# A change to a kernel

A Trainium2 kernel in Tile. Each change is traced through the code before it is run; then its result is given, and at the end why.

## The inputs

From the reference program:

~~~python
D_MODEL = 1024
BATCH = 1
SEQ = 512
DEPTH = 2
N_EVEN = (DEPTH + 1) // 2
N_ODD = DEPTH // 2
RMS_EPS = 1e-6
MLA_HEADS = 8
MLA_NOPE = 64
MLA_ROPE = 32
MLA_V = 64
Q_LORA = 384
KV_LORA = 256
ROPE_BASE = 10000.0
Q_BLOCK = 128
MLA_OUT = MLA_HEADS * MLA_V
MLA_COLS = Q_LORA + KV_LORA + MLA_ROPE
RWKV_HEAD = 64
RWKV_DIM = D_MODEL // 2
RWKV_HEADS = RWKV_DIM // RWKV_HEAD
DECAY_LORA = 64
AAA_LORA = 64
GATE_LORA = 128
RWKV_GN_EPS = RWKV_HEAD * 1e-5
RWKV_COLS = 3 * RWKV_DIM + DECAY_LORA + AAA_LORA + GATE_LORA
IN_EVEN = MLA_COLS + RWKV_COLS
MIX_EVEN = MLA_OUT + RWKV_DIM
HG_K = 128
HG_HEADS = D_MODEL // HG_K
HG_V = D_MODEL // HG_HEADS
HG_QK_DIM = HG_HEADS * HG_K
HG_V_DIM = HG_HEADS * HG_V
HG_CHUNK = 32
IN_ODD = 2 * HG_QK_DIM + 2 * HG_V_DIM
FFN_HIDDEN = -(-8 * D_MODEL // (3 * 256)) * 256
kernel_name = 'hybrid_mla_rwkv7_hgrn2_adaln'
_first_inputs = setup_inputs
~~~

The reference program's inputs, by name, type and shape:

~~~text
x: float32 [1, 512, 1024]
c: float32 [1, 1024]
positions: int32 [1, 512]
ada_w: float32 [2, 1024, 6144]
ada_b: float32 [2, 6144]
norm_mix: float32 [2, 1024]
norm_ffn: float32 [2, 1024]
w_in_even: float32 [1, 1024, 2464]
mla_q_norm: float32 [1, 384]
mla_w_uq: float32 [1, 384, 768]
mla_kv_norm: float32 [1, 256]
mla_w_ukv: float32 [1, 256, 1024]
rwkv_mu: float32 [1, 1792]
rwkv_w0: float32 [1, 512]
rwkv_w2: float32 [1, 64, 512]
rwkv_a0: float32 [1, 512]
rwkv_a2: float32 [1, 64, 512]
rwkv_g2: float32 [1, 128, 512]
rwkv_k_k: float32 [1, 512]
rwkv_k_a: float32 [1, 512]
rwkv_r_k: float32 [1, 8, 64]
rwkv_ln_w: float32 [1, 512]
rwkv_ln_b: float32 [1, 512]
w_out_even: float32 [1, 1024, 1024]
w_in_odd: float32 [1, 1024, 4096]
hg_lb_logits: float32 [2, 1024]
hg_out_norm: float32 [1, 128]
w_out_odd: float32 [1, 1024, 1024]
ffn_w_gate: float32 [2, 1024, 2816]
ffn_w_up: float32 [2, 1024, 2816]
ffn_w_down: float32 [2, 2816, 1024]
final_norm: float32 [1024]
~~~

## The kernel

This version passes the check below. Parts that the changes do not touch are left out, as marked.

~~~python
from contextlib import ExitStack
import numpy as np
import concourse.bass as bass
import concourse.tile as tile
from concourse import mybir
F32 = mybir.dt.float32
F32R = mybir.dt.float32r
I32 = mybir.dt.int32
U8 = mybir.dt.uint8
AF = mybir.ActivationFunctionType
ALU = mybir.AluOpType
AX = mybir.AxisListType
PSUM = bass.MemoryType.PSUM
P = 128
T = 512
D = 1024
KT = 8
NB = 4
HID = 2816
HT = 22
C_DEC = float(np.exp(-0.5))
EPS = 1e-6
SCALE = 96.0 ** -0.5
NEG = -3.0e38
TWO_PI = 6.283185307179586
PI2_A = 6.28125
MAGIC = 12582912.0
def _cut(v, bits):
    m, e = np.frexp(v)
    return float(np.ldexp(np.floor(m * 2.0 ** bits), e - bits))
PI2_B = _cut(TWO_PI - PI2_A, 11)
PI2_C = float(np.float32(TWO_PI - PI2_A - PI2_B))
INV_FREQ = np.array([
    1.0, 0.5623413324356079, 0.3162277638912201, 0.17782793939113617, 0.10000000149011612,
    0.05623412877321243, 0.03162277862429619, 0.017782794311642647, 0.009999999776482582,
    0.005623413249850273, 0.003162277862429619, 0.0017782794311642647, 0.0010000000474974513,
    0.000562341301701963, 0.0003162277862429619, 0.00017782794020604342], np.float32)
class Cols:
    def __init__(self):
        self.at, self.n = {}, 0
    def add(self, name, n):
        self.at[name] = (self.n, n)
        self.n += n
PRM = Cols()
for _n, _k in (("ada_b", 96), ("norm_mix", 16), ("norm_ffn", 16), ("final_norm", 8),
               ("q_norm", 3), ("kv_norm", 2), ("mu", 14), ("w0", 4), ("a0", 4), ("k_k", 4),
               ("k_a", 4), ("r_k", 4), ("ln_b", 4), ("lb", 16), ("out_norm", 1)):
    PRM.add(_n, _k)
CST = Cols()
for _n, _k in (("ident", 128), ("causal", 512), ("B2", 2), ("invf", 1), ("phase", 1)):
    CST.add(_n, _k)
MSK = Cols()
for _n, _k in (("rw", 256), ("hg", 320), ("diag", 128)):
    MSK.add(_n, _k)
def _const_arrays():
# ... lines 56 to 58 left out
    def put(a, cols, name, v):
        o, n = cols.at[name]
        a[:, o:o + n] = v
    put(c, CST, "ident", np.eye(P))
    put(c, CST, "causal", np.where(np.arange(T)[None] <= i[:, None] + 3 * P, 0.0, NEG))
    e = (i[:64, None] % 32 == i[None] % 32).astype(np.float32)
    put(c, CST, "B2", np.stack([i < 64, i >= 64], 1))
    f = np.concatenate([INV_FREQ, INV_FREQ, -INV_FREQ, INV_FREQ])
    put(c, CST, "invf", np.concatenate([f, f])[:, None])
    ph = np.concatenate([np.full(32, np.pi / 2), np.zeros(32)])
    put(c, CST, "phase", np.concatenate([ph, ph])[:, None])
    s, t = i[:, None] % 64, i[None] % 64
    even = np.where(i[None] < 64, s <= t, s < t)
    odd = np.where(i[None] < 64, s < t, s <= t)
    put(m, MSK, "rw", np.concatenate([even, odd], 1))
    s = i[:, None]
    lv = []
    for b in (1, 2, 4, 8, 16):
        tr = i[(i // b) % 2 == 1][None]
        lv.append((s // b + 1 == tr // b) & ((s // b) % 2 == 0))
    put(m, MSK, "hg", np.concatenate(lv, 1))
    put(m, MSK, "diag", np.eye(P))
    return c, m, e
def _build(tc, I, out, dbg=None):
    nc = tc.nc
    with ExitStack() as ctx:
        _body(ctx, tc, nc, I, out, dbg or {})
def _body(ctx, tc, nc, I, out, dbg):
    V, S_, G, TE = nc.vector, nc.scalar, nc.gpsimd, nc.tensor
    cnt = [0]
    def nm(s):
        cnt[0] += 1
        return f"{s}_{cnt[0]}"
    def pools(stack, *specs, space=None):
        def make(bufs, n=T, dt=F32):
            tag = nm("p")
            kw = {"space": space} if space else {}
            pool = stack.enter_context(tc.tile_pool(name=tag, bufs=bufs, **kw))
            return lambda d=None: pool.tile([P, n], d or dt, tag=tag, name=nm("t"))
        return [make(*sp) if isinstance(sp, tuple) else make(sp) for sp in specs]
    cp = ctx.enter_context(tc.tile_pool(name="cp", bufs=1))
    WR, WH, WL = pools(ctx, (2, 1024), (2, 1024, F32R), (2, 1024, F32R))
    tp = ctx.enter_context(tc.tile_pool(name="tp", bufs=8))
    X_, = pools(ctx, 8)
    TB = {1: 4, 2: 4, 4: 12, 8: 12}
    def t_(n, dt=F32):
        return tp.tile([P, n], dt, tag=f"t{n}", name=nm("t"), bufs=TB[n])
    def dump(name, ap):
        if name in dbg:
            nc.sync.dma_start(out=dbg[name], in_=ap)
    def load(pool, name, n, dt=F32):
        t = pool.tile([P, n], dt, name="c_" + name)
        nc.sync.dma_start(out=t, in_=I[name])
        return t
    prm = load(cp, "prm", PRM.n)
    xT = [X_() for _ in range(KT)]
    for k in range(KT):
        nc.sync.dma_start(out=xT[k], in_=I["xT"][k])
    cst = load(cp, "cst", CST.n)
    ones = cp.tile([P, 1], F32, name="ones")
    V.memset(ones, 1.0)
    msk = cp.tile([P, MSK.n], U8, name="msk")
    def pr(name, j=0, n=1):
        o, _ = PRM.at[name]
        return prm[:, o + j:o + j + n]
    def cs_(name):
        o, n = CST.at[name]
        return cst[:, o:o + n]
    def mk(name, j=0, n=None):
        o, w = MSK.at[name]
        return msk[:, o + j:o + j + (n or w)]
    ident = cs_("ident")
    blk = lambda b: slice(b * P, (b + 1) * P)
    c4 = lambda t: t.rearrange("p (c t) -> p c t", c=4)
    c8 = lambda t: t.rearrange("p (c t) -> p c t", c=8)
    def split(raw, hi, lo, n=T, eng=None):
        S_.copy(hi[:, :n], raw[:, :n])
        (eng or V).tensor_tensor(out=lo[:, :n], in0=raw[:, :n], in1=hi[:, :n].bitcast(F32), op=ALU.subtract)
    def wload(ap, n, eng=None):
        raw = WR()
        nc.sync.dma_start(out=raw[:, :n], in_=ap)
        hi, lo = WH(), WL()
        split(raw, hi, lo, n, eng)
        return hi, lo
    def mm3(ps, w, offs, xs, first=True, last=True):
        n = len(offs)
        hi, lo = w
        for q, o in enumerate(offs):
            xh, xl = xs[q]
            a, b = hi[:, o:o + P], lo[:, o:o + P]
            TE.matmul(ps, a, xh, start=first and q == 0, stop=False)
            TE.matmul(ps, b, xh, start=False, stop=False)
            TE.matmul(ps, a, xl, start=False, stop=last and q == n - 1)
    OFF = [k * P for k in range(KT)]
    def dense(PA, ap, xs):
        w = wload(ap, len(xs) * P)
        ps = PA()
        mm3(ps, w, OFF[:len(xs)], xs)
        return ps
    def rsqrt(src, n, mul, add, cap=None):
        v = t_(n)
        V.tensor_scalar(out=v, in0=src, scalar1=mul, scalar2=add, op0=ALU.mult, op1=ALU.add)
        i = t_(n, I32)
        V.tensor_single_scalar(out=i, in_=v.bitcast(I32), scalar=1, op=ALU.logical_shift_right)
        y = t_(n, I32)
        V.tensor_scalar(out=y, in0=i, scalar1=-1.0, scalar2=float(0x5F3759DF), op0=ALU.mult, op1=ALU.add)
        y = y.bitcast(F32)
        for _ in range(3):
            a = t_(n)
            V.scalar_tensor_tensor(out=a, in0=y, scalar=-0.5, in1=y, op0=ALU.mult, op1=ALU.mult)
            V.tensor_tensor(out=a, in0=a, in1=v, op=ALU.mult)
            z = t_(n)
            V.scalar_tensor_tensor(out=z, in0=a, scalar=1.5, in1=y, op0=ALU.add, op1=ALU.mult)
            y = z
        if cap is not None:
            V.tensor_single_scalar(out=y, in_=y, scalar=cap, op=ALU.min)
        return y
    def transpose4(ps, src):
        for b in range(NB):
            TE.transpose(ps[:, blk(b)], src[:, blk(b)], ident)
    def rms_bc(tiles, n, alloc, PB):
        acc = None
        for x in tiles:
            sq = alloc()
            S_.activation(sq, x, AF.Square)
            if acc is None:
                acc = sq
            else:
                V.tensor_tensor(out=acc, in0=acc, in1=sq, op=ALU.add)
        ps = PB()
        for b in range(NB):
            TE.matmul(ps[:, b:b + 1], acc[:, blk(b)], ones, start=b == 0, stop=b == NB - 1)
        y = rsqrt(ps[:, :NB], NB, 1.0 / n, EPS)
        e = alloc()
        V.tensor_copy(c4(e), y.unsqueeze(2).to_broadcast([P, NB, P]))
        ps = PB()
        transpose4(ps, e)
        return ps
    cond = cp.tile([P, D], F32, name="cond")
    nc.sync.dma_start(out=cond, in_=I["c"])
    S_.activation(cond, cond, AF.Silu)
    mods = [cp.tile([P, 48], F32, name=f"mod{l}") for l in range(2)]
    gA = [[cp.tile([P, KT], F32, name=f"gA{l}{s}") for s in range(2)] for l in range(2)]
    def ada(l, j, alloc):
# ... lines 203 to 213 left out
        V.scalar_tensor_tensor(out=mods[l][:, j:j + 1], in0=a[:, 0:1], scalar=a[:, 1:2],
                               in1=pr("ada_b", 48 * l + j), op0=ALU.add, op1=ALU.add)
        for s, name, o in ((0, "norm_mix", 8), (1, "norm_ffn", 32)):
            if o <= j < o + 8:
                V.scalar_tensor_tensor(out=gA[l][s][:, j - o:j - o + 1], in0=mods[l][:, j:j + 1], scalar=1.0,
                                       in1=pr(name, 8 * l + j - o), op0=ALU.add, op1=ALU.mult)
    def mod_tile(l, s, k, rb, M_, H_):
        sh = 24 * s + k
        u = M_()
        V.scalar_tensor_tensor(out=u, in0=xT[k], scalar=gA[l][s][:, k:k + 1], in1=rb, op0=ALU.mult, op1=ALU.mult)
        b = mods[l][:, sh:sh + 1]
        hi, lo = H_(), H_()
        S_.activation(hi, u, AF.Identity, bias=b)
        V.scalar_tensor_tensor(out=lo, in0=u, scalar=b, in1=hi.bitcast(F32), op0=ALU.add, op1=ALU.subtract)
        return hi, lo
    def norm_h(l, s, M_, H_, PB):
        rb = rms_bc(xT, D, M_, PB)
        return [mod_tile(l, s, k, rb, M_, H_) for k in range(KT)]
    def residual(ps, k, gate):
        V.scalar_tensor_tensor(out=xT[k], in0=ps, scalar=gate, in1=xT[k], op0=ALU.mult, op1=ALU.add)
    def ffn(l, extra=()):
        with ExitStack() as st:
            H_, A_, M_, AD = pools(st, (16, T, F32R), (22, T, F32R), 8, (4, 1024))
            PA, PB = pools(st, 6, 2, space=PSUM)
            todo = list(extra)
            def more(n):
                for _ in range(n):
                    if todo:
                        ada(*todo.pop(0), AD)
# ... lines 243 to 263 left out
    with ExitStack() as l0:
        RP, M_ = pools(l0, 21, 20)
        HR = lambda: M_(F32R)
        AB, = pools(l0, (1, 8 * 1024))
        lp = l0.enter_context(tc.tile_pool(name="lp", bufs=1))
        yh = [None] * KT
        pairs = [None] * 4
        e_all = lp.tile([P, 32], F32, name="e_all")
        bon = lp.tile([P, 32], F32, name="bon")
        bon3 = bon.rearrange("p (b h) -> p b h", b=4)
        trig = lp.tile([P, T], F32, name="trig")
# ... lines 275 to 278 left out
        SCA, = pools(l0, (1, 1024))
        with ExitStack() as ph:
            RT, = pools(ph, 9)
            pp = ph.enter_context(tc.tile_pool(name="pp", bufs=1))
            omu = pp.tile([P, 14], F32, name="omu")
            V.tensor_scalar(out=omu, in0=pr("mu", 0, 14), scalar1=-1.0, scalar2=1.0, op0=ALU.mult, op1=ALU.add)
            oka = pp.tile([P, 4], F32, name="oka")
            V.tensor_scalar(out=oka, in0=pr("k_a", 0, 4), scalar1=-1.0, scalar2=1.0, op0=ALU.mult, op1=ALU.add)
            G.memset(A_all, 0.0)
            rst = pp.tile([P, T], F32, name="rst")
            G.memset(rst, 1.0)
            G.memset(c8(rst)[:, :, 0:1], 0.0)
            def shifted(j, ps, alloc):
                o = alloc()
                S_.activation(o, ps, AF.Copy, scale=omu[:, j:j + 1])
                V.scalar_tensor_tensor(out=o[:, 1:], in0=ps[:, :T - 1], scalar=pr("mu", j), in1=o[:, 1:],
                                       op0=ALU.mult, op1=ALU.add)
                return o
            hs = []
            with ExitStack() as st:
                PA, PP = pools(st, 6, 2, space=PSUM)
# ... lines 300 to 309 left out
            PS, PT, PO = pools(l0, 2, 1, 1, space=PSUM)
            PP, PA = pools(ph, 1, 3, space=PSUM)
# ... lines 312 to 318 left out
            def rw_prep(p, d, wa):
# ... lines 320 to 323 left out
                S_.activation(sw, zw, AF.Sigmoid, bias=pr("w0", p))
                za = PO()
                TE.matmul(za, w2a2[64:128, blk(p)], wa[64:128], start=True, stop=True)
                a = RT()
                S_.activation(a, za, AF.Sigmoid, bias=pr("a0", p))
                cs = RT()
                S_.activation(cs, k, AF.Square, scale=pr("k_k", p))
                ss = PP()
                for b in range(NB):
                    TE.matmul(ss[:, 2 * b:2 * b + 2], cs[:, blk(b)], cs_("B2"), start=b == 0, stop=b == NB - 1)
                ri = rsqrt(ss[:, :8], 8, 1.0, 0.0, cap=1e12)
                V.tensor_copy(c8(cs), ri.unsqueeze(2).to_broadcast([P, 8, 64]))
                yield
                rb = PP()
                transpose4(rb, cs)
                kk = RT()
                V.scalar_tensor_tensor(out=kk, in0=k, scalar=pr("k_k", p), in1=rb, op0=ALU.mult, op1=ALU.mult)
                pi = RT()
                V.tensor_tensor_scan(pi, rst, sw, 0.0, ALU.mult, ALU.add)
                mid = t_(8)
                V.tensor_copy(mid.unsqueeze(2), c8(pi)[:, :, 31:32])
                V.tensor_tensor(out=c8(pi), in0=c8(pi), in1=mid.unsqueeze(2).to_broadcast([P, 8, 64]),
                                op=ALU.subtract)
                pw = sw
                S_.activation(pw, pi, AF.Exp, scale=-C_DEC)
                S_.activation(pi, pi, AF.Exp, scale=C_DEC)
                pm, pn = t_(8), t_(8)
                S_.activation(pm, mid, AF.Exp, scale=C_DEC)
                S_.activation(pn, mid, AF.Exp, scale=-C_DEC)
                V.tensor_tensor(out=e_all[:, 8 * p:8 * p + 7].unsqueeze(2), in0=c8(pw)[:, 0:7, 63:64],
                                in1=pn[:, 1:8].unsqueeze(2), op=ALU.mult)
                k2 = cs
                V.tensor_scalar(out=k2, in0=a, scalar1=pr("k_a", p), scalar2=oka[:, p:p + 1],
                                op0=ALU.mult, op1=ALU.add)
                V.tensor_tensor(out=k2, in0=k2, in1=k, op=ALU.mult)
                rk = k
                V.scalar_tensor_tensor(out=rk, in0=r, scalar=pr("r_k", p), in1=k2, op0=ALU.mult, op1=ALU.mult)
                yield
                bp = PP()
                for b in range(NB):
                    TE.matmul(bp[:, 2 * b:2 * b + 2], rk[:, blk(b)], cs_("B2"), start=b == 0, stop=b == NB - 1)
                V.tensor_copy(bon3[:, :, 2 * p:2 * p + 2], bp[:, :8].rearrange("p (b h) -> p b h", b=4))
                ar, bk = [RP(), RP()], [RP(), RP()]
                g2v = lambda t, q: t[:, 256 * q:256 * q + 256].rearrange("p (g t) -> p g t", g=2)
                g4v = lambda t, q: t[:, 256 * q:256 * q + 256].rearrange("p (g w t) -> p g w t", g=2, w=2)
                inner = lambda t: t.rearrange("p (g x) -> p g x", g=2)[:, :, 64:192]
                inner4 = lambda t: t.rearrange("p (g w t) -> p g w t", g=2, w=4)[:, :, 1:3, :]
                outer = lambda t: t.rearrange("p (g w t) -> p g w t", g=2, w=4)[:, :, 0:4:3, :]
                for q in range(2):
                    V.tensor_tensor(out=inner(ar[q])[:, :, 1:], in0=g2v(kk, q)[:, :, 1:],
                                    in1=g2v(pw, q)[:, :, :P - 1], op=ALU.mult)
                    V.tensor_tensor(out=inner4(ar[q])[:, :, :, 0:1], in0=g4v(kk, q)[:, :, :, 0:1],
                                    in1=pm[:, 4 * q:4 * q + 4].rearrange("p (g w) -> p g w", g=2).unsqueeze(3),
                                    op=ALU.mult)
                    V.tensor_tensor(out=outer(ar[q]), in0=g4v(r, q), in1=g4v(pw, q), op=ALU.mult)
                V.scalar_tensor_tensor(out=kk, in0=kk, scalar=-1.0, in1=a, op0=ALU.mult, op1=ALU.mult)
                for q in range(2):
                    V.tensor_tensor(out=inner(bk[q]), in0=g2v(kk, q), in1=g2v(pi, q), op=ALU.mult)
                    V.tensor_tensor(out=outer(bk[q]), in0=g4v(k2, q), in1=g4v(pi, q), op=ALU.mult)
                pairs[p] = dict(ar=ar, bk=bk, v=v)
            sc = SCA()
            sc5 = sc.rearrange("p (j g h) -> p g h j", j=32, g=4)
            def a_mats(p):
                for hp in range(2):
                    rows = slice(64 * hp, 64 * hp + 64)
                    for w in range(2):
                        ps = PS()
                        for g in range(4):
                            c = 2 * g + w
                            TE.matmul(ps[:, blk(g)], chunk(pairs[p]["bk"], c)[rows], chunk(pairs[p]["ar"], c)[rows],
                                      start=g == 0, stop=g == 3)
                        dst = A5[:, hp, :, w, p]
                        V.copy_predicated(dst, mk("rw", P * w, P).unsqueeze(1).to_broadcast([P, 4, P]), c4(ps))
                        o = 64 - 64 * w
                        for b in range(2):
                            rr = slice(o + 32 * b, o + 32 * b + 32)
                            S_.copy(sc5[rr, :, 4 * hp + p], dst[rr, :, o + 32 * b:o + 32 * b + 32])
            proj = lambda j, alloc: pre[j] if j < 6 else shifted(j, dense(PA, I["win0"][j - 6], hs), alloc)
            wa = proj(0, RT)
            S_.activation(wa[0:64], wa[0:64], AF.Tanh)
            todo = iter(())
            for p in range(4):
                d = {}
                d["k"] = proj(2 + 3 * p, X_)
                next(todo, None)
                d["r"] = proj(3 + 3 * p, X_)
                for _ in todo:
                    pass
# ... lines 412 to 422 left out
        with ExitStack() as ph:
            RM, = pools(ph, 4)
            Rm = []
            with ExitStack() as st:
                SC, GS = pools(st, (2, 1024), (2, 256))
                tmp_, = pools(st, (3, 1024))
                PG, = pools(st, 2, space=PSUM)
# ... lines 430 to 433 left out
                def at(t, row, col, *dims):
                    return bass.AP(tensor=t.tensor, offset=t.offset + 32 * row + col,
                                   ap=[list(t.ap[0])] + [list(d) for d in dims])
                for s in range(15):
# ... lines 438 to 488 left out
            with ExitStack() as st:
                XS, YS, YN, UV, BN, GT = pools(st, 2, 2, 2, 4, 2, 1)
                PX, PU, PT_ = pools(st, 2, 1, 1, space=PSUM)
# ... lines 492 to 497 left out
                def natural(g):
                    ps = PT_()
                    for p in range(4):
                        TE.transpose(ps[:, blk(p)], pairs[p]["v"][:, blk(g)], ident)
                    ev, od = UV(), UV()
                    S_.copy(ev[0:64], ps[0:64])
                    S_.copy(od[64:128], ps[64:128])
                    G.memset(ev[64:128], 0.0)
                    G.memset(od[0:64], 0.0)
                    return ev, od
# ... lines 508 to 551 left out
                def finish(c, uv, xy, yo, ys):
                    yrow = slice(yo, yo + 64)
                    for h in range(8):
                        TE.matmul(xy[yrow, h64(h)], A4[c][:, h % 2, h // 2, yrow], uv[:, h64(h)],
                                  start=c == 0 and h == 0, stop=h == 7, tile_position=(0, yo))
                    S_.copy(ys[yrow], xy[yrow])
                def group_norm(g, ys, ev, od):
# ... lines 559 to 565 left out
                    var = t_(8)
                    V.tensor_reduce(out=var, in_=c8(sq), axis=AX.X, op=ALU.add)
                    rs = rsqrt(var, 8, 1.0 / 64, 64e-5)
                    V.tensor_tensor(out=c8(ys), in0=c8(ys), in1=b8(rs), op=ALU.mult)
                    G.tensor_tensor(out=ys, in0=ys, in1=lnw, op=ALU.mult)
                    for rows, src in ((slice(0, 64), ev), (slice(64, 128), od)):
                        G.tensor_tensor(out=c8(sq)[rows], in0=c8(src)[rows],
                                        in1=bon3[rows, g, :].unsqueeze(2).to_broadcast([64, 8, 64]), op=ALU.mult)
                    V.tensor_tensor(out=ys, in0=ys, in1=sq, op=ALU.add)
                    ps = PT_()
                    for p in range(4):
                        TE.matmul(ps[:, blk(p)], g2[:, blk(p)], sg[:, blk(g)], start=p == 0, stop=p == 3)
                    gt = GT()
                    S_.copy(gt, ps)
                    ps = PT_()
                    transpose4(ps, ys)
                    yf = YN()
                    for p in range(4):
                        V.scalar_tensor_tensor(out=yf[:, blk(p)], in0=ps[:, blk(p)], scalar=pr("ln_b", p),
                                               in1=gt[:, blk(p)], op0=ALU.add, op1=ALU.mult)
                    for p in range(4):
                        hi, lo = yh[4 + p]
                        S_.copy(hi[:, blk(g)], yf[:, blk(p)])
                        V.tensor_tensor(out=lo[:, blk(g)], in0=yf[:, blk(p)], in1=hi[:, blk(g)].bitcast(F32),
                                        op=ALU.subtract)
                def keys(c):
                    ps = PT_()
                    for p in range(4):
                        TE.transpose(ps[:, blk(p)], chunk(pairs[p]["bk"], c), ident)
                    bn = BN()
                    S_.copy(bn, ps)
                    return bn
                nat = {}
                bns = {}
                done = None
                for c in range(8):
# ... lines 602 to 604 left out
                    uv = nat[c // 2][c % 2]
                    bn = keys(c) if c < 7 else None
                    xy, yo = chain(c, uv, bn)
                    if done:
                        group_norm(*done)
                        done = None
                    finish(c, uv, xy, yo, ys)
                    if c % 2:
                        done = (c // 2, ys) + nat[c // 2]
                group_norm(*done)
        pos, ang = X_(I32), X_()
        nc.sync.dma_start(out=pos, in_=I["pos"])
        V.tensor_copy(ang, pos)
        V.tensor_scalar(out=ang, in0=ang, scalar1=cs_("invf"), scalar2=None, op0=ALU.mult)
        n = pos.bitcast(F32)
        def reduce(turn, consts):
            V.tensor_scalar(out=n, in0=ang, scalar1=1.0 / turn, scalar2=MAGIC, op0=ALU.mult, op1=ALU.add)
            V.tensor_scalar(out=n, in0=n, scalar1=-MAGIC, scalar2=None, op0=ALU.add)
            for c in consts:
                V.scalar_tensor_tensor(out=ang, in0=n, scalar=-c, in1=ang, op0=ALU.mult, op1=ALU.add)
        reduce(TWO_PI * 4096.0, [c * 4096.0 for c in (PI2_A, PI2_B, PI2_C)])
        reduce(TWO_PI, (PI2_A, PI2_B, PI2_C))
        V.tensor_scalar(out=ang, in0=ang, scalar1=cs_("phase"), scalar2=None, op0=ALU.add)
        reduce(TWO_PI, (TWO_PI,))
        V.tensor_scalar(out=ang, in0=ang, scalar1=3.1415925, scalar2=-3.1415925, op0=ALU.min, op1=ALU.max)
        S_.activation(trig, ang, AF.Sin)
        dump("trig", trig)
        raw = []
        def latent(j):
            ps = dense(PS, I["winl"][j], hs)
            u = X_()
            S_.copy(u, ps)
            raw.append(u)
        for j in range(6):
            latent(j)
        def latents(us, gain):
            rb = rms_bc(us, len(us) * P, M_, PO)
            parts = []
            for j, u in enumerate(us):
                V.scalar_tensor_tensor(out=u, in0=u, scalar=gain(j), in1=rb, op0=ALU.mult, op1=ALU.mult)
                hi, lo = HR(), HR()
                split(u, hi, lo)
                parts.append((hi, lo))
            return parts
        kr = raw[2]
        ckv = latents(raw[0:2], lambda j: pr("kv_norm", j))
        cq = latents(raw[3:6], lambda j: pr("q_norm", j))
        V.tensor_tensor(out=kr[0:64], in0=kr[0:64], in1=trig[0:64], op=ALU.mult)
        kr4, em = PS(), M_()
        nc.sync.dma_start(out=em[0:64, :P], in_=I["E"])
        TE.matmul(kr4, em[0:64, :P], kr[0:64], start=True, stop=True)
        kT = [M_(), M_()]
        for q in range(2):
            rope = slice(64, 128) if q == 0 else slice(0, 64)
            S_.copy(kT[q][rope], kr4[rope])
        wv = wload(I["wv"], 1024)
        vn = [X_() for _ in range(NB)]
        for b in range(NB):
            ps = PS()
            for k in range(2):
                (ch, cl), cols = ckv[k], slice(k * T, (k + 1) * T)
                TE.matmul(ps, ch[:, blk(b)], wv[0][:, cols], start=k == 0, stop=False)
                TE.matmul(ps, ch[:, blk(b)], wv[1][:, cols], start=False, stop=False)
                TE.matmul(ps, cl[:, blk(b)], wv[0][:, cols], start=False, stop=k == 1)
            S_.copy(vn[b], ps)
        halves = [(slice(64 * q, 64 * q + 64), slice(64 - 64 * q, 128 - 64 * q)) for q in range(2)]
        mla = {}
        o_pairs = []
        def scores(h, i):
            par = h % 2
            nope, rope = halves[par]
            if i == 0 and par == 0:
                mla["w"] = wload(I["wq"][h // 2], 768)
                kps = PS()
                mm3(kps, wload(I["wk"][h // 2], 256), OFF[:2], ckv)
                for q in range(2):
                    S_.copy(kT[q][halves[q][0]], kps[halves[q][0]])
                o_pairs.append(X_())
            if i == 0:
                qps = PS()
                mm3(qps, mla["w"], [par * 384 + k * P for k in range(3)], cq)
                qt = M_()
                S_.copy(qt[nope], qps[nope])
                V.tensor_tensor(out=qt[rope], in0=qps[rope], in1=trig[rope], op=ALU.mult)
                mla["q"], mla["sum", h] = qt, t_(4)
            nk = (i + 1) * P
            sps = PS()
            TE.matmul(sps[:, :nk], mla["q"][:, blk(i)], kT[par][:, :nk], start=True, stop=True)
            mn = t_(1)
            V.tensor_tensor_reduce(out=sps[:, :nk], in0=sps[:, :nk], in1=cs_("causal")[:, 3 * P - i * P:], scale=-SCALE,
                                   scalar=-NEG, op0=ALU.add, op1=ALU.min, accum_out=mn)
            pt = M_()
            S_.activation(pt[:, :nk], sps[:, :nk], AF.Exp, bias=mn, scale=-1.0,
                          accum_out=mla["sum", h][:, i:i + 1])
            return pt
        def values(h, i, pt):
            nk = (i + 1) * P
            if i == 0:
                mla["o"] = PO()
            ops = mla["o"]
            tps = PT()
            for j in range(i + 1):
                TE.transpose(tps[:, blk(j)], pt[:, blk(j)], ident)
            pT = M_()
            S_.copy(pT[:, :nk], tps[:, :nk])
            for j in range(i + 1):
                TE.matmul(ops[:, i * 64:(i + 1) * 64], pT[:, blk(j)], vn[j][:, h * 64:(h + 1) * 64],
                          start=j == 0, stop=j == i)
            if i == NB - 1:
                rc = t_(4)
                V.reciprocal(rc, mla["sum", h])
                V.tensor_tensor(out=o_pairs[h // 2].rearrange("p (b w v) -> p b w v", b=NB, w=2)[:, :, h % 2, :],
                                in0=ops[:, :256].rearrange("p (b v) -> p b v", b=NB),
                                in1=rc.unsqueeze(2).to_broadcast([P, NB, 64]), op=ALU.mult)
                if h % 2:
                    ps = PT()
                    transpose4(ps, o_pairs[h // 2])
                    hi, lo = HR(), HR()
                    S_.copy(hi, ps)
                    V.tensor_tensor(out=lo, in0=ps, in1=hi.bitcast(F32), op=ALU.subtract)
                    yh[h // 2] = (hi, lo)
                ada(0, 16 + h, WR)
        before = None
        for h in range(8):
            for i in range(NB):
                pt = scores(h, i)
                if before:
                    values(*before)
                before = (h, i, pt)
        values(*before)
        xT = [X_() for _ in range(KT)]
        for k in range(KT):
            nc.sync.dma_start(out=xT[k], in_=I["xT"][k])
        for half in range(2):
            for k in range(KT):
                ps = dense([PS, PT, PO][k % 3], I["wo0"][k, :, half * T:(half + 1) * T], yh[4 * half:4 * half + 4])
                residual(ps, k, mods[0][:, 16 + k:17 + k])
                ada(0, 24 + 8 * half + k, M_)
    for k in range(KT):
        dump(f"x1_{k}", xT[k])
    ffn(0, [(0, j) for j in range(40, 48)] + [(1, j) for j in range(48)])
    with ExitStack() as l1:
        O_, H_, R_, C_, M_, Z_, N_ = pools(l1, (16, T, F32R), (16, T, F32R), 10, 8, 8, (4, 256), (2, P))
        PA, PB, PC, PD = pools(l1, 3, 2, 2, 1, space=PSUM)
        lb, olb = cp.tile([P, 8], F32, name="lb"), cp.tile([P, 8], F32, name="olb")
        l0_, l1_ = pr("lb", 0, 8), pr("lb", 8, 8)
        mx, e0, e1 = t_(8), t_(8), t_(8)
        V.tensor_tensor(out=mx, in0=l0_, in1=l1_, op=ALU.max)
        V.tensor_tensor(out=e0, in0=l0_, in1=mx, op=ALU.subtract)
        V.tensor_tensor(out=e1, in0=l1_, in1=mx, op=ALU.subtract)
        S_.activation(e0, e0, AF.Exp)
        S_.activation(e1, e1, AF.Exp)
        V.tensor_tensor(out=mx, in0=e0, in1=e1, op=ALU.add)
        V.reciprocal(mx, mx)
        V.tensor_tensor(out=e0, in0=e0, in1=mx, op=ALU.mult)
        V.tensor_tensor(out=e1, in0=e1, in1=mx, op=ALU.mult)
        V.tensor_tensor(out=e1, in0=e0, in1=e1, op=ALU.add)
        V.tensor_tensor(out=lb, in0=e1, in1=e0, op=ALU.subtract)
        V.tensor_scalar(out=olb, in0=lb, scalar1=-1.0, scalar2=1.0, op0=ALU.mult, op1=ALU.add)
        hs = norm_h(1, 0, M_, H_, PB)
        oh = []
        def hg_head(h):
            w1 = lambda j: I["win1"][4 * h + j]
            f = R_()
            S_.activation(f, dense(PA, w1(0), hs), AF.Sigmoid)
            V.tensor_scalar(out=f, in0=f, scalar1=olb[:, h:h + 1], scalar2=lb[:, h:h + 1],
                            op0=ALU.mult, op1=ALU.add)
            kk = R_()
            V.tensor_scalar(out=kk, in0=f, scalar1=-1.0, scalar2=1.0, op0=ALU.mult, op1=ALU.add)
            q = R_()
            S_.activation(q, dense(PA, w1(1), hs), AF.Silu)
            vt = R_()
            S_.copy(vt, dense(PA, w1(2), hs))
            gt = R_()
            S_.activation(gt, dense(PA, w1(3), hs), AF.Silu)
            return h, f, kk, q, vt, gt
        def hg_mix(h, f, kk, q, vt, gt):
            at = C_()
            G.memset(at, 0.0)
            dps = PB()
            for c in range(NB):
                TE.matmul(dps[:, blk(c)], kk[:, blk(c)], q[:, blk(c)], start=True, stop=True)
            V.copy_predicated(c4(at), mk("diag").unsqueeze(1).to_broadcast([P, NB, P]), c4(dps))
            V.tensor_tensor(out=q, in0=q, in1=f, op=ALU.mult)
            vn_ = C_()
            ps = PC()
            transpose4(ps, vt)
            S_.copy(vn_, ps)
            tot, nt = f, T
            for lv in range(7):
                b = 1 << lv
                half = lambda t, w: t.rearrange("p (n w b) -> p n w b", w=2, b=b)[:, :, w, :]
                lps = PB()
                if b < 32:
                    for c in range(NB):
                        TE.matmul(lps[:, c * 64:(c + 1) * 64], kk[:, blk(c)], half(q[:, blk(c)], 1),
                                  start=True, stop=True)
                    V.copy_predicated(at.rearrange("p (c n w b) -> p c n w b", c=4, w=2, b=b)[:, :, :, 1, :],
                                      mk("hg", 64 * lv, 64).rearrange("p (n b) -> p n b", b=b)
                                      .unsqueeze(1).to_broadcast([P, NB, 64 // b, b]),
                                      lps[:, :256].rearrange("p (c n b) -> p c n b", c=4, b=b))
                else:
                    for w in range(0, P, 2 * b):
                        for c in range(NB):
                            o = c * P + w
                            TE.matmul(lps[w:w + b, c * b:(c + 1) * b], kk[:, o:o + b], q[:, o + b:o + 2 * b],
                                      start=True, stop=True, tile_position=(0, w))
                        S_.copy(c4(at)[w:w + b, :, w + b:w + 2 * b],
                                lps[w:w + b, :4 * b].rearrange("p (c t) -> p c t", c=4))
                n2 = nt // 2
# ... lines 815 to 826 left out
            S = None
            for c in range(NB):
                sl = blk(c)
                TE.matmul(ops[:, sl], at[:, sl], vn_[:, sl], start=True, stop=c == 0)
                if c:
                    TE.matmul(ops[:, sl], q[:, sl], S, start=False, stop=True)
                if c < NB - 1:
                    sps = PC()
                    TE.matmul(sps[:, :P], kn[:, sl], vn_[:, sl], start=True, stop=True)
                    n = N_()
                    if c:
                        V.scalar_tensor_tensor(out=n, in0=S, scalar=tot[:, c:c + 1], in1=sps[:, :P],
                                               op0=ALU.mult, op1=ALU.add)
                    else:
                        V.tensor_copy(n, sps[:, :P])
                    S = n
            sq = C_()
            S_.activation(sq, ops, AF.Square)
            ss = t_(4)
            V.tensor_reduce(out=ss, in_=c4(sq), axis=AX.X, op=ALU.add)
            rs = rsqrt(ss, 4, 1.0 / P, EPS)
            V.tensor_tensor(out=c4(sq), in0=c4(ops), in1=rs.unsqueeze(2).to_broadcast([P, NB, P]), op=ALU.mult)
            ps = PC()
            transpose4(ps, sq)
            V.scalar_tensor_tensor(out=gt, in0=ps, scalar=pr("out_norm"), in1=gt, op0=ALU.mult, op1=ALU.mult)
            hi, lo = O_(), O_()
            split(gt, hi, lo)
            oh.append((hi, lo))
        for h in range(8):
            hg_mix(*hg_head(h))
        for k in range(KT):
            residual(dense(PA, I["wo1"][k], oh), k, mods[1][:, 16 + k:17 + k])
    for k in range(KT):
        dump(f"x3_{k}", xT[k])
    ffn(1)
    with ExitStack() as st:
        M_, = pools(st, 12)
        PB, = pools(st, 2, space=PSUM)
        rb = rms_bc(xT, D, M_, PB)
        for k in range(KT):
            o = M_()
            V.scalar_tensor_tensor(out=o, in0=xT[k], scalar=pr("final_norm", k), in1=rb, op0=ALU.mult, op1=ALU.mult)
            nc.sync.dma_start(out=out[k], in_=o)
def _tiles(w, cols=None):
    k, n = w.shape
    return w.reshape(k // P, P, n // P, P).transpose(2, 1, 0, 3).reshape(n // P, P, k)
def _layout(x, c, positions, ada_w, ada_b, norm_mix, norm_ffn, w_in_even, mla_q_norm, mla_w_uq, mla_kv_norm,
            mla_w_ukv, rwkv_mu, rwkv_w0, rwkv_w2, rwkv_a0, rwkv_a2, rwkv_g2, rwkv_k_k, rwkv_k_a, rwkv_r_k,
            rwkv_ln_w, rwkv_ln_b, w_out_even, w_in_odd, hg_lb_logits, hg_out_norm, w_out_odd, ffn_w_gate,
            ffn_w_up, ffn_w_down, final_norm):
    a = {}
    a["xT"] = x[0].T.reshape(KT, P, T)
    col = lambda v: v.reshape(-1, P).T
    w = w_in_even[0]
    rw = 672
    swap = np.concatenate([np.arange(16, 32), np.arange(16)])
    order = [rw + 1536 + np.arange(128), rw + 1664 + np.arange(128)]
    for p in range(4):
        for o in (512, 0, 1024):
            order.append(rw + o + p * P + np.arange(P))
    order = np.concatenate(order)
    mu = rwkv_mu[0][order - rw]
    a["win0a"] = w[:, order[:768]].reshape(KT, P, 768)
    a["win0"] = _tiles(w[:, order[768:]])
    wk = w[:, 640:672]
    a["winl"] = _tiles(np.concatenate([w[:, 384:640], wk, wk[:, swap], wk, wk[:, swap], w[:, :384]], 1))
    uq = mla_w_uq[0].reshape(384, 8, 96)
    heads = []
    for h in range(8):
        n, r = uq[:, h, :64], uq[:, h, 64:]
        rr = [r, r[:, swap]]
        heads.append(np.concatenate([n] + rr if h % 2 == 0 else rr + [n], 1))
    a["wq"] = _tiles(np.concatenate(heads, 1)).reshape(4, 2, P, 384).transpose(0, 2, 1, 3).reshape(4, P, 768)
    ukv = mla_w_ukv[0].reshape(256, 8, 128)
    a["wk"] = _tiles(ukv[:, :, :64].reshape(256, 512))
    a["wv"] = ukv[:, :, 64:].reshape(2, P, 512).transpose(1, 0, 2).reshape(P, 1024)
    a["wo0"] = _tiles(w_out_even[0])
    a["w2a2"] = np.concatenate([rwkv_w2[0], rwkv_a2[0]], 0)
    a["g2"] = rwkv_g2[0]
    a["lnw"] = np.broadcast_to(rwkv_ln_w[0], (P, T))
    wi = w_in_odd[0].reshape(D, 4, 8, P)
    a["win1"] = _tiles(wi[:, [1, 0, 2, 3]].transpose(0, 2, 1, 3).reshape(D, 4096))
    a["wo1"] = _tiles(w_out_odd[0])
    for l in range(2):
        a[f"fg{l}"] = _tiles(ffn_w_gate[l])
        a[f"fu{l}"] = _tiles(ffn_w_up[l])
        a[f"fd{l}"] = _tiles(ffn_w_down[l])
        a[f"ada{l}"] = ada_w[l].T.reshape(48, P, D)
    cols = dict(ada_b=col(ada_b), norm_mix=col(norm_mix), norm_ffn=col(norm_ffn),
                final_norm=col(final_norm), q_norm=col(mla_q_norm), kv_norm=col(mla_kv_norm), mu=col(mu),
                w0=col(rwkv_w0), a0=col(rwkv_a0), k_k=col(rwkv_k_k), k_a=col(rwkv_k_a), r_k=col(rwkv_r_k),
                ln_b=col(rwkv_ln_b), lb=col(hg_lb_logits), out_norm=col(hg_out_norm))
    a["prm"] = np.concatenate([cols[n] for n in PRM.at], 1)
    a["c"] = np.broadcast_to(c[0], (P, D))
    a["pos"] = np.broadcast_to(positions[0].astype(np.int32), (P, T))
    a["cst"], a["msk"], a["E"] = _const_arrays()
    return {k: np.ascontiguousarray(v) for k, v in a.items()}
def kernel(**inputs):
    import concourse.bacc as bacc
# ... lines 926 to 928 left out
    I = {k: nc.dram_tensor(f"in_{k}", v.shape, mybir.dt.from_np(v.dtype), kind="ExternalInput").ap()
         for k, v in arrays.items()}
    out = nc.dram_tensor("out_0", (KT, P, T), F32, kind="ExternalOutput").ap()
    with tile.TileContext(nc) as tc:
        _build(tc, I, out)
    r = run_bass_kernel_spmd(nc, [{f"in_{k}": v for k, v in arrays.items()}], core_ids=[0])
    got = np.asarray(r.results[0]["out_0"])
    return np.ascontiguousarray(got.reshape(D, T).T).reshape(1, T, D)
~~~

## The check

Each version is built for the chip and then run in the instruction-level simulator with its race detector on. The run must end, and the outputs must be finite and agree with the reference within bounds. A version can fail by a data race, a semaphore race, a deadlock, NaN or inf, wrong values, a read of memory that it has not written, or a refusal by the build. The simulator fills memory that was never written with NaN and refuses most reads of bytes that still belong to an earlier tile. Tile gives a tile its slot at its first write; tiles of one tag take their slots in the order in which the code first writes them, while other ready work may be reordered; a deadlock over slots is found when the kernel is built.

## Change 1, to the kernel above

~~~diff
--- before.py
+++ after.py
@@ -21,7 +21,7 @@
 C_DEC = float(np.exp(-0.5))
 EPS = 1e-6
 SCALE = 96.0 ** -0.5
-NEG = -3.0e38
+NEG = -1.0e30
 TWO_PI = 6.283185307179586
 PI2_A = 6.28125
 MAGIC = 12582912.0
@@ -100,7 +100,7 @@
     WR, WH, WL = pools(ctx, (2, 1024), (2, 1024, F32R), (2, 1024, F32R))
     tp = ctx.enter_context(tc.tile_pool(name="tp", bufs=8))
     X_, = pools(ctx, 8)
-    TB = {1: 4, 2: 4, 4: 12, 8: 12}
+    TB = {1: 4, 2: 4, 4: 8, 8: 10}
     def t_(n, dt=F32):
         return tp.tile([P, n], dt, tag=f"t{n}", name=nm("t"), bufs=TB[n])
     def dump(name, ap):
@@ -115,8 +115,10 @@
     for k in range(KT):
         nc.sync.dma_start(out=xT[k], in_=I["xT"][k])
     cst = load(cp, "cst", CST.n)
-    ones = cp.tile([P, 1], F32, name="ones")
+    ones, means = cp.tile([P, 1], F32, name="ones"), cp.tile([P, 2], F32, name="means")
     V.memset(ones, 1.0)
+    V.memset(means[:, 0:1], 1.0 / 256)
+    V.memset(means[:, 1:2], 1.0 / 384)
     msk = cp.tile([P, MSK.n], U8, name="msk")
     def pr(name, j=0, n=1):
         o, _ = PRM.at[name]
@@ -387,7 +389,7 @@
                 for hp in range(2):
                     rows = slice(64 * hp, 64 * hp + 64)
                     for w in range(2):
-                        ps = PS()
+                        ps = PA()
                         for g in range(4):
                             c = 2 * g + w
                             TE.matmul(ps[:, blk(g)], chunk(pairs[p]["bk"], c)[rows], chunk(pairs[p]["ar"], c)[rows],
@@ -629,26 +631,39 @@
         V.tensor_scalar(out=ang, in0=ang, scalar1=3.1415925, scalar2=-3.1415925, op0=ALU.min, op1=ALU.max)
         S_.activation(trig, ang, AF.Sin)
         dump("trig", trig)
-        raw = []
-        def latent(j):
+        lat = []
+        sums = PO()
+        for j in range(5):
             ps = dense(PS, I["winl"][j], hs)
-            u = X_()
-            S_.copy(u, ps)
-            raw.append(u)
-        for j in range(6):
-            latent(j)
-        def latents(us, gain):
-            rb = rms_bc(us, len(us) * P, M_, PO)
-            parts = []
-            for j, u in enumerate(us):
-                V.scalar_tensor_tensor(out=u, in0=u, scalar=gain(j), in1=rb, op0=ALU.mult, op1=ALU.mult)
-                hi, lo = HR(), HR()
-                split(u, hi, lo)
-                parts.append((hi, lo))
-            return parts
-        kr = raw[2]
-        ckv = latents(raw[0:2], lambda j: pr("kv_norm", j))
-        cq = latents(raw[3:6], lambda j: pr("q_norm", j))
+            gain = pr("kv_norm", j) if j < 2 else pr("q_norm", j - 2)
+            hi, lo = (HR(), HR()) if j < 2 else (X_(F32R), X_(F32R))
+            S_.activation(hi, ps, AF.Copy, scale=gain)
+            V.scalar_tensor_tensor(out=lo, in0=ps, scalar=gain, in1=hi.bitcast(F32), op0=ALU.mult, op1=ALU.subtract)
+            lat.append((hi, lo))
+            sq = X_()
+            S_.activation(sq, ps, AF.Square)
+            if j in (0, 2):
+                acc = sq
+            else:
+                V.tensor_tensor(out=acc, in0=acc, in1=sq, op=ALU.add)
+            if j in (1, 4):
+                q = j // 2 // 2
+                for b in range(NB):
+                    TE.matmul(sums[:, 4 * q + b:4 * q + b + 1], acc[:, blk(b)], means[:, q:q + 1],
+                              start=j == 1 and b == 0, stop=j == 4 and b == NB - 1)
+        ckv, cq = lat[:2], lat[2:]
+        ps = dense(PS, I["winl"][5], hs)
+        kr = M_()
+        S_.copy(kr[0:64], ps[0:64])
+        rkq = lp.tile([P, 12], F32, name="rkq")
+        rs = rsqrt(sums[:, :8], 8, 1.0, EPS)
+        V.tensor_copy(rkq[:, :8], rs)
+        V.tensor_single_scalar(out=rkq[:, 8:12], in_=rs[:, 4:8], scalar=-SCALE, op=ALU.mult)
+        rbk = M_()
+        V.tensor_copy(c4(rbk), rkq[:, 0:4].unsqueeze(2).to_broadcast([P, NB, P]))
+        ps = PO()
+        transpose4(ps, rbk)
+        S_.copy(rbk, ps)
         V.tensor_tensor(out=kr[0:64], in0=kr[0:64], in1=trig[0:64], op=ALU.mult)
         kr4, em = PS(), M_()
         nc.sync.dma_start(out=em[0:64, :P], in_=I["E"])
@@ -658,7 +673,7 @@
             rope = slice(64, 128) if q == 0 else slice(0, 64)
             S_.copy(kT[q][rope], kr4[rope])
         wv = wload(I["wv"], 1024)
-        vn = [X_() for _ in range(NB)]
+        vn = [M_() for _ in range(NB)]
         for b in range(NB):
             ps = PS()
             for k in range(2):
@@ -666,7 +681,7 @@
                 TE.matmul(ps, ch[:, blk(b)], wv[0][:, cols], start=k == 0, stop=False)
                 TE.matmul(ps, ch[:, blk(b)], wv[1][:, cols], start=False, stop=False)
                 TE.matmul(ps, cl[:, blk(b)], wv[0][:, cols], start=False, stop=k == 1)
-            S_.copy(vn[b], ps)
+            S_.activation(vn[b], ps, AF.Copy, scale=rkq[:, b:b + 1])
         halves = [(slice(64 * q, 64 * q + 64), slice(64 - 64 * q, 128 - 64 * q)) for q in range(2)]
         mla = {}
         o_pairs = []
@@ -678,7 +693,7 @@
                 kps = PS()
                 mm3(kps, wload(I["wk"][h // 2], 256), OFF[:2], ckv)
                 for q in range(2):
-                    S_.copy(kT[q][halves[q][0]], kps[halves[q][0]])
+                    V.tensor_tensor(out=kT[q][halves[q][0]], in0=kps[halves[q][0]], in1=rbk[halves[q][0]], op=ALU.mult)
                 o_pairs.append(X_())
             if i == 0:
                 qps = PS()
@@ -691,8 +706,8 @@
             sps = PS()
             TE.matmul(sps[:, :nk], mla["q"][:, blk(i)], kT[par][:, :nk], start=True, stop=True)
             mn = t_(1)
-            V.tensor_tensor_reduce(out=sps[:, :nk], in0=sps[:, :nk], in1=cs_("causal")[:, 3 * P - i * P:], scale=-SCALE,
-                                   scalar=-NEG, op0=ALU.add, op1=ALU.min, accum_out=mn)
+            V.tensor_tensor_reduce(out=sps[:, :nk], in0=sps[:, :nk], in1=cs_("causal")[:, 3 * P - i * P:], scale=rkq[:, 8 + i:9 + i],
+                                   scalar=3.0e38, op0=ALU.add, op1=ALU.min, accum_out=mn)
             pt = M_()
             S_.activation(pt[:, :nk], sps[:, :nk], AF.Exp, bias=mn, scale=-1.0,
                           accum_out=mla["sum", h][:, i:i + 1])
@@ -746,7 +761,8 @@
     with ExitStack() as l1:
         O_, H_, R_, C_, M_, Z_, N_ = pools(l1, (16, T, F32R), (16, T, F32R), 10, 8, 8, (4, 256), (2, P))
         PA, PB, PC, PD = pools(l1, 3, 2, 2, 1, space=PSUM)
-        lb, olb = cp.tile([P, 8], F32, name="lb"), cp.tile([P, 8], F32, name="olb")
+        lp = l1.enter_context(tc.tile_pool(name="lp1", bufs=1))
+        lb, olb = lp.tile([P, 8], F32, name="lb"), lp.tile([P, 8], F32, name="olb")
         l0_, l1_ = pr("lb", 0, 8), pr("lb", 8, 8)
         mx, e0, e1 = t_(8), t_(8), t_(8)
         V.tensor_tensor(out=mx, in0=l0_, in1=l1_, op=ALU.max)
@@ -889,7 +905,7 @@
     a["win0a"] = w[:, order[:768]].reshape(KT, P, 768)
     a["win0"] = _tiles(w[:, order[768:]])
     wk = w[:, 640:672]
-    a["winl"] = _tiles(np.concatenate([w[:, 384:640], wk, wk[:, swap], wk, wk[:, swap], w[:, :384]], 1))
+    a["winl"] = _tiles(np.concatenate([w[:, 384:640], w[:, :384], wk, wk[:, swap], wk, wk[:, swap]], 1))
     uq = mla_w_uq[0].reshape(384, 8, 96)
     heads = []
     for h in range(8):
~~~

### Trace

1. Hunks in order, no judgement.
 - NEG goes from -3.0e38 to -1.0e30, which reaches the "causal" constant.
 - TB: tag t4 goes from 12 to 8 slots, t8 from 12 to 10.
 - A new constant tile `means` [P,2] is added, with two memsets.
 - `a_mats` takes its PSUM tile from PA (3 banks) instead of PS (2).
 - The latents are rewritten: gain is applied at once, squares go to X_, token sums to one PO tile, cq to X_(F32R), ckv to HR; `rkq` [P,12] and `rbk` are new.
 - `vn` moves from X_ to M_ and is scaled by `rkq[:, b:b+1]`.
 - The kT nope rows are multiplied by `rbk`.
 - The score scale becomes `rkq[:, 8 + i:9 + i]`, and the min seed is 3.0e38.
 - lb/olb move to a pool lp1.
 - The columns of `winl` are reordered.

2. NEG. The line computes (s + mask) * scale and then takes a min. A masked entry is now about -1e30 * (-0.102 * r), where r is the query's inverse rms. EPS limits r to 1000, so the value stays below about 1.1e32 and cannot overflow; with the old -3e38 a large r could have. Exp then gets mn minus about 1e29 * r and gives 0. The seed 3.0e38 lies above every entry, and the diagonal is unmasked, so mn is a real score. Finite.

3. TB. `rsqrt` allocates v, i, y and three pairs a, z: nine tiles. At any point only v, the current y, a and the new z are live, so four. In rw_prep `mid`, `pm`, `pn` are added with `rsqrt` finished. For t4, at most two `mla["sum", h]` and one rc are live. Ten and eight slots suffice on the printed lines. Part of group_norm and rw_prep is left out.

4. `means`. Does the tuple assignment share one slot of a bufs=1 pool? Both tiles carry their own `name`, as lb and olb did in one tuple. `load` also creates several cp tiles under the variable t, told apart by name. Columns 0 and 1 are both written before use. Dividers 256 and 384 match KV_LORA and Q_LORA.

5. `a_mats` on PA. PS 2 + PT 1 + PO 1 + PP 1 + PA 3 = 8 banks, unchanged. Each trip writes four column blocks, start at g=0 only; `copy_predicated` and `S_.copy` follow, the latter on A5, so the bank frees. PA's other user, `dense(PA, ...)`, is evacuated by `shifted`. The calls of `a_mats` are in left-out lines, so whether each lies inside `ph` is not visible.

6. The latent loop by hand.
 - j=0: hi, lo from HR, sq0 becomes acc.
 - j=1: sq1 is added to acc; q = 1//2//2 = 0; columns 0..3 are written with `means[:, 0:1]`, start at b=0.
 - j=2: acc = sq2. j=3: added.
 - j=4: q = 4//2//2 = 1; columns 4..7 with 1/384, no start.
 Do columns 4..7 accumulate onto stale data? The Trainium skill's PSUM page says a first_mm matmul clears the bits of the whole 2 KiB bank over the quadrants written, and a later matmul without it overwrites where the bit is clear. The j=1, b=0 matmul has M=128, so all four quadrants are cleared, and columns 4..7 are overwritten. `sums[:, :8]` is fully written before `rsqrt` reads it, and nobody takes PO between.

7. Readers of `ps`: ScalarE writes hi, VectorE computes lo, ScalarE squares. lo and Square have no data dependence, and both read one bank, which would raise a collision. Tile's bank tracker serialises two engines on one bank within a tensor, reads included, so they do not meet.

8. X_ slots (8). pos and ang have ended by Sin; sq1 ends at the j=1 add and sq0 with the j=1 matmuls. At j=4: hi2, lo2, sq2, hi3, lo3, hi4, lo4, sq4 = 8, since sq3 freed at the j=3 add. Exactly full, not over. In attention cq holds 6 and one o_pair is live, freed by its transposes before the next is written. The xT reload needs all 8; cq is last read at h=7, i=0, so it frees.

9. M_ slots (20). Now ckv is written while hs lives. If hs holds 16 of them, 16 + 4 = 20. Could another long-lived tile sit there? In the passing code at the end of h=5: ckv 4, cq 6, kT 2, yh[0..1] 4, qt 1, pt(6,0) 1, and the new hi, lo make 20, so nothing else stays there through attention. `kr` is first written from the dense of j=5, the last reader of hs, so it gets a slot. In the new attention: ckv 4, rbk 1, kT 2, vn 4 = 11 against the former 12. This has one slot more slack. At the end of h=7: vn 4, kT 2, yh 8 and a few temporaries fit.

10. Layout. Blocks 0-1 are w[:, 384:640], 2-4 are w[:, :384], 5 is wk/swap twice. Gains `kv_norm` j and `q_norm` j-2 match. kr rows 0:64 are copied and only 0:64 are read. The rope key was unnormalised before (`raw[2]`), and still is.

11. Deferred norm. `sums` holds token t of block b at partition t, column b. Scores place query tokens on partitions, so column 8+i is -SCALE*r of block i; it covers nope and rope rows alike, both linear in cq. vn has tokens on partitions, so column b is right. For kT the factor runs along the free axis: `rbk` is broadcast, transposed per block, copied back, giving r(b,t) at column b*128+t on every partition. The overwrite of rbk waits for the transposes through tracked dependences. kps (PSUM) and rbk (SBUF) start at the same partition.

12. Operand legality. `AF.Copy` with a [P,1] scale is used in `shifted`. `scalar_tensor_tensor` has one PSUM tensor. The new case is a [P,1] operand as `scale` of `tensor_tensor_reduce`, beside an immediate seed. The Trainium skill's scalar page allows a scalar operand read per partition at fp32; it does not say which fields of this instruction take one. This is the residual risk.

13. lp1 lives as long as `hg_head`. Space: `means` and `rkq` add less than the cut in TB saves, so no growth. Later ffn and final norm do not read lb.

14. Weighing. No fault follows from the printed lines. The riskiest access is the write of ckv and cq, which leaves the M_ and X_ pools full. Next come the pointer `scale` and the unseen `a_mats` calls. The forecast is a pass.

Verdict before the run: it passes the check (chance of passing: 81 in 100).

### Result

The version passed the check.

## Why change 1 passed

A near version deadlocked:

~~~text
DeadlockException: Deadlock detected!
Tile t_536_2481 (needed by I-2483, InstTensorScalarPtr from kernel.py::644) is waiting for a slot of tag 'p_14' of pool 'p_14' (bufs=20); all of that tag's slots are held by t_102_416, t_103_417, t_114_463, t_115_464, t_126_510, t_127_511, t_138_557, t_139_558, t_528_2443, t_529_2444, t_530_2447, t_535_2480, t_54_228, t_55_229, t_66_275, t_67_276, t_78_322, t_79_323, t_90_369, t_91_370.
Tile t_552_2562 (needed by I-2563, InstMatmult from kernel.py::151) is waiting for a slot of tag 'p_149' of pool 'p_149' (bufs=2); all of that tag's slots are held by t_534_2455, t_545_2525.
[cut]
~~~

From that version to this one (the hunks that bear on the fault; one other is left out):

~~~diff
--- before.py
+++ after.py
@@ -632,30 +632,30 @@
         S_.activation(trig, ang, AF.Sin)
         dump("trig", trig)
-        kr = X_()
-        lat, sums = [], []
-        for j in range(6):
+        lat = []
+        sums = PO()
+        for j in range(5):
             ps = dense(PS, I["winl"][j], hs)
-            if j == 2:
-                S_.copy(kr[0:64], ps[0:64])
-                continue
-            gain = pr("kv_norm", j) if j < 2 else pr("q_norm", j - 3)
+            gain = pr("kv_norm", j) if j < 2 else pr("q_norm", j - 2)
             hi, lo = (HR(), HR()) if j < 2 else (X_(F32R), X_(F32R))
             S_.activation(hi, ps, AF.Copy, scale=gain)
             V.scalar_tensor_tensor(out=lo, in0=ps, scalar=gain, in1=hi.bitcast(F32), op0=ALU.mult, op1=ALU.subtract)
             lat.append((hi, lo))
-            sq = M_()
+            sq = X_()
             S_.activation(sq, ps, AF.Square)
-            if j in (0, 3):
-                sums.append(sq)
+            if j in (0, 2):
+                acc = sq
             else:
-                V.tensor_tensor(out=sums[-1], in0=sums[-1], in1=sq, op=ALU.add)
+                V.tensor_tensor(out=acc, in0=acc, in1=sq, op=ALU.add)
+            if j in (1, 4):
+                q = j // 2 // 2
+                for b in range(NB):
+                    TE.matmul(sums[:, 4 * q + b:4 * q + b + 1], acc[:, blk(b)], means[:, q:q + 1],
+                              start=j == 1 and b == 0, stop=j == 4 and b == NB - 1)
         ckv, cq = lat[:2], lat[2:]
-        ps = PO()
-        for q in range(2):
-            for b in range(NB):
-                TE.matmul(ps[:, 4 * q + b:4 * q + b + 1], sums[q][:, blk(b)], means[:, q:q + 1],
-                          start=q == 0 and b == 0, stop=q == 1 and b == NB - 1)
+        ps = dense(PS, I["winl"][5], hs)
+        kr = M_()
+        S_.copy(kr[0:64], ps[0:64])
         rkq = lp.tile([P, 12], F32, name="rkq")
-        rs = rsqrt(ps[:, :8], 8, 1.0, EPS)
+        rs = rsqrt(sums[:, :8], 8, 1.0, EPS)
         V.tensor_copy(rkq[:, :8], rs)
         V.tensor_single_scalar(out=rkq[:, 8:12], in_=rs[:, 4:8], scalar=-SCALE, op=ALU.mult)
~~~

Tag `p_14` is `M_`, with 20 slots. The easiest break is here: sixteen are likely `hs`, read until the last `dense(PS, ..., hs)`, so only four are free through the latent loop. This version puts exactly four tiles there, `(HR(), HR()) if j < 2`. `sq = X_()` keeps the squares out, and `kr = M_()` is first written after the last reader of `hs`.

In the near version `sq = M_()`, and the last read of `sums[0]` comes only after the loop. The message lists 20 holders: sixteen older ones, then t_528, t_529, t_530 (j=0: hi, lo, sq) and t_535 (j=1: hi). t_536, the j=1 `lo`, gets nothing. Its source t_534 then keeps one `PS` bank. By the numbering t_545 is the j=3 result, likely held for its own square, and t_552, the j=4 `dense`, finds no bank. The remaining denses never run, so `hs` never frees.

`X_` can take the squares because the j=1 add and the early matmuls into `sums` free the kv pair, and the j=3 add frees the j=3 square. At j=4 it holds six cq tiles, `acc` and `sq`: 8 of 8. A `kr` first written there at j=2, as in the near version, would be a ninth.

The deciding rule, that a tile takes a free slot at its first write and keeps it until its last use, agrees with the stated check and the message.

The trace in hindsight. The forecast was right. Steps 8 and 9 decided it: 8 of 8 in `X_`, 16 + 4 = 20 in `M_`, and `kr` after the last reader of `hs`. One count in step 9 is false: "at the end of h=5: ckv 4, cq 6 ... make 20". The last read of `ckv` is in `scores(6, 0)`, which comes before `values(5, 3)`, so 16 remain and the inference "nothing else stays there" did not follow. The near message supplies the missing evidence, since its 20 holders leave room for no other tile. Steps 3 and 5 rested partly on left-out lines. The pass settles in the build and the simulator the pointer `scale` of step 12, the slot cuts of step 3 and the `a_mats` calls of step 5; on a chip these are not run.

To carry over. When temporaries are moved between pools inside a loop that still reads a large resident set, count each pool's live tiles per trip up to that set's last reader. A sum kept for a matmul after the loop costs a slot on every trip until then.
